# A change to a kernel

A Trainium2 kernel in raw Bass. Each change is traced through the code before it is run; then its result is given, and at the end why.

## The inputs

From the reference program:

~~~python
D_MODEL = 1024
BATCH = 1
SEQ = 1024
DEPTH = 2
DEC_BATCH = 8
DEC_SEQ = 4
PAST_LEN = 1024
PAGE_SIZE = 128
N_MIXERS = 2
N_SWA_LAYERS = (DEPTH + 1) // 2
N_MLA_LAYERS = DEPTH // 2
SWA_HEADS = 16
SWA_KV_HEADS = 4
SWA_GROUP = SWA_HEADS // SWA_KV_HEADS
SWA_HEAD_DIM = 64
WINDOW = 128
SWA_BLOCK = WINDOW
MLA_HEADS = 16
MLA_Q_LORA = 384
MLA_KV_LORA = 256
MLA_NOPE = 64
MLA_ROPE = 32
MLA_V = 64
MLA_Q_BLOCK = 128
ROPE_THETA = 10000.0
N_GROUPS = 8
EXPERTS_PER_GROUP = 8
N_EXPERTS = N_GROUPS * EXPERTS_PER_GROUP
TOP_K = 2
D_EXPERT = 256
MOE_BLOCK = 128
RMS_EPS = 1e-6
NEG_INF = -1e30
kernel_name = 'hybrid_swa_mla_hmoe_step'
~~~

The reference program's inputs, by name, type and shape:

~~~text
x_prompt: float32 [1, 1024, 1024]
x_sample: float32 [8, 4, 1024]
cache_swa_k: float32 [1, 8, 128, 4, 64]
cache_swa_v: float32 [1, 8, 128, 4, 64]
cache_mla_latent: float32 [1, 80, 128, 256]
cache_mla_krope: float32 [1, 80, 128, 32]
page_table: int32 [8, 8]
norm_attn: float32 [2, 1024]
norm_ffn: float32 [2, 1024]
norm_final: float32 [1024]
swa_w_qkv: float32 [1, 1024, 1536]
swa_b_qkv: float32 [1, 1536]
swa_sinks: float32 [1, 16]
swa_w_o: float32 [1, 1024, 1024]
swa_b_o: float32 [1, 1024]
mla_w_dqkv: float32 [1, 1024, 672]
mla_norm_q: float32 [1, 384]
mla_norm_kv: float32 [1, 256]
mla_w_uq: float32 [1, 384, 1536]
mla_w_uk: float32 [1, 256, 16, 64]
mla_w_uv: float32 [1, 256, 16, 64]
mla_w_o: float32 [1, 1024, 1024]
moe_w_group: float32 [2, 1024, 8]
moe_b_group: float32 [2, 8]
moe_w_expert: float32 [2, 1024, 64]
moe_b_expert: float32 [2, 64]
moe_w_gate: float32 [2, 64, 1024, 256]
moe_w_up: float32 [2, 64, 1024, 256]
moe_w_down: float32 [2, 64, 256, 1024]
~~~

## The kernel

This version passes the check below. Parts that the changes do not touch are left out, as marked.

~~~python
from contextlib import ExitStack
import numpy as np
import concourse.bass as bass
from concourse import mybir
F32 = mybir.dt.float32
I32 = mybir.dt.int32
ACT = mybir.ActivationFunctionType
ALU = mybir.AluOpType
AX = mybir.AxisListType
P = 128
D = 1024
SEQ = 1024
NB = 8
NT = 4
NS = NB * NT
PT = SEQ // P
TILES = PT + 1
ROWS = TILES * P
KC = D // P
HEADS = 16
KVH = 4
GRP = HEADS // KVH
HD = 64
# ... lines 24 to 28 left out
NOPE = 64
ROPE = 32
QD = NOPE + ROPE
# ... lines 32 to 55 left out
    first = np.where(ok & (k >= WIN), -dist, NEG)
    sb = np.zeros((P, WIN + NT))
# ... lines 58 to 62 left out
    causal = np.where(np.arange(P)[None, :] <= q, 0.0, NEG)
# ... lines 64 to 87 left out
def over_tiles(eng, body):
    body(0, 0, False)
    body(1, 1, False)
    with eng.Fori(2, PT - 1, 2) as t:
        body(t, 0, False)
        body(t + 1, 1, False)
    body(PT, 0, True)
def nth(t, s):
    return (t - s + 2) * 8
def wait_if(eng, sem, n):
    if not isinstance(n, int) or n > 0:
        eng.wait_ge(sem, n)
# ... lines 100 to 102 left out
class Chain:
    def __init__(self, eng, sem, per_tile=0):
        self.eng, self.sem, self.per_tile, self.base, self.n = eng, sem, per_tile, 0, 0
    def tile(self, t):
        self.base, self.n = t * self.per_tile, 0
    def link(self, ins):
        self.n += 1
        ins.then_inc(self.sem, 1)
        self.eng.wait_ge(self.sem, self.base + self.n)
# ... lines 112 to 115 left out
class Phase:
# ... lines 117 to 123 left out
    def sb(self, name, shape, dt=F32):
        return self.stack.enter_context(self.nc.sbuf_tensor(self.tag + name, shape, dt))
    def ps(self, name, shape, dt=F32):
        return self.stack.enter_context(self.nc.psum_tensor(self.tag + name, shape, dt))
    def sem(self, name):
        self.taken.append(self.nc.alloc_semaphore(self.tag + name))
        return self.taken[-1]
    def sems(self, name, n):
        return [self.sem(f"{name}{i}") for i in range(n)]
# ... lines 133 to 158 left out
    ident = cst["ident"]
    PAIRS = HEADS // 2
# ... lines 161 to 165 left out
        bias = c.sb("bias", [P, QKV])
# ... lines 167 to 170 left out
        ps_t = c.ps("ps_t", [P, D])
        ps_q = c.ps("ps_q", [P, 2, 512])
        ps_s = c.ps("ps_s", [P, 2, 2, 2 * WIN])
        ps_p = c.ps("ps_p", [P, 4, P])
        ps_o = c.ps("ps_o", [P, HEADS // 2, HD])
# ... lines 176 to 185 left out
            qT = c.sb("qT", [P, KC, P])
            kT = c.sb("kT", [P, 2, KVH, P])
            s = c.sb("s", [P, 2, 2, 2 * WIN])
            p = c.sb("p", [P, 2, 2, 2 * WIN])
            pT = c.sb("pT", [P, 2, 4, P])
            nm, den, tmp, esink = (c.sb(n, [P, HEADS]) for n in ("nm", "den", "tmp", "esink"))
            w_in, small_in = c.sems("w_in", 3), c.sem("small_in")
            x_in = c.sems("x_in", 2)
# ... lines 194 to 197 left out
            s_made, s_done, p_done = c.sem("s_made"), c.sem("s_done"), c.sem("p_done")
            pT_made, pT_done, o_made, o_done = (c.sem(n) for n in ("pT_made", "pT_done", "o_made", "o_done"))
            es_in, es_done = c.sem("es_in"), c.sem("es_done")
            chain, kv_out = c.sem("chain"), c.sem("kv_out")
# ... lines 202 to 251 left out
                    def exps(i):
                        n = PAIRS * t + i
                        eng.wait_ge(s_done, n + 1)
                        wait_if(eng, pT_made, n - 1)
                        if i % 4 == 0:
                            wait_if(eng, o_done, 2 * t + i // 4 - 1)
                        for j in range(2):
                            hh = head(i, j)
                            ins = eng.activation(p[:, i % 2, j, :], s[:, i % 2, j, :], ACT.Exp,
                                                 bias=nm[:, hh:hh + 1], accum_out=den[:, hh:hh + 1])
                            ins.then_inc(p_done, 1)
# ... lines 263 to 386 left out
                    def scores(i):
                        wait_if(eng, s_done, PAIRS * t + i - 1)
                        g = i // 2
                        a = HD * (i % 2)
                        for j in range(2):
                            for b, which in enumerate((1 - sl, sl)):
                                ins = eng.matmul(ps_s[:, i % 2, j, WIN * b:WIN * b + WIN], qT[a:a + HD, 2 * g + j, :],
                                                 kT[a:a + HD, which, g, :], start=True, stop=True)
                        ins.then_inc(s_made, 1)
                    def turn(i):
                        n = PAIRS * t + i
                        eng.wait_ge(p_done, 2 * n + 2)
                        wait_if(eng, pT_done, n)
                        for j in range(2):
                            for b in range(2):
                                ins = eng.transpose(ps_p[:, 2 * j + b, :], p[:, i % 2, j, WIN * b:WIN * b + WIN], ident[:])
                        ins.then_inc(pT_made, 1)
# ... lines 404 to 432 left out
def swa_sample_attention(nc, io, dram, cst, o_all, stack, q, kv, sink, ps_t, ps_q, ps_s, ps_p, ps_o):
    ident = cst["ident"]
    NK = WIN + NT
    with ExitStack() as inner:
# ... lines 437 to 440 left out
        bias = c.sb("bias", [P, NK])
        sinkr = c.sb("sinkr", [P, 1])
        qs = c.sb("qs", [HD, NB, KVH, 32])
        kT = c.sb("kT", [HD, NB, KVH, NK])
        s = c.sb("s", [P, NB, NK])
        nm, den, es, rden = (c.sb(n, [P, NB]) for n in ("nm", "den", "es", "rden"))
        pT = c.sb("pT", [P, NB, P])
        pnT = c.sb("pnT", [NT, NB, P])
        o = c.sb("o", [P, NB, HD])
        cache_in, vn_in, sink_in, outs, o_out, o_in = (c.sem(n) for n in ("cache_in", "vn_in", "sink_in", "outs", "o_out", "o_in"))
        cleared, turned, copied, q_made, q_done, made, done = (c.sem(n) for n in ("cleared", "turned", "copied", "q_made", "q_done", "made", "done"))
        s_made, s_added, chain, exped = c.sem("s_made"), c.sem("s_added"), c.sem("chain"), c.sem("exped")
# ... lines 453 to 534 left out
        def _(eng):
# ... lines 536 to 569 left out
            for b in range(NB):
                for g in range(KVH):
                    r = slice(32 * g, 32 * g + 32)
# ... lines 573 to 579 stand in the diff
        c = Phase(nc, stack, f"c{layer}_")
# ... lines 581 to 583 left out
        b_out = c.sb("b_out", [P, D])
# ... lines 585 to 602 stand in the diff
        block = stack.enter_context(nc.Block())
# ... lines 604 to 626 stand in the diff
            eng.dma_start(wr[:, :, NG:], io["moe_w_expert"][layer].rearrange("(p c) n -> p c n", c=KC)).then_inc(small_in, 16)
            eng.dma_start(gain[:], io["norm_ffn"][layer:layer + 1, :].partition_broadcast(P)).then_inc(small_in, 16)
            eng.dma_start(b_r[:, 0:NG], io["moe_b_group"][layer:layer + 1, :].partition_broadcast(P)).then_inc(small_in, 16)
            eng.dma_start(b_r[:, NG:], io["moe_b_expert"][layer:layer + 1, :].partition_broadcast(P)).then_inc(small_in, 16)
            if layer == 0:
                eng.dma_start(b_out[:], b_o.partition_broadcast(P)).then_inc(small_in, 16)
            def oT_out(t):
                eng.wait_ge(oT_made, t + 1)
                eng.copy(oT[:], ps_t[:].rearrange("p (c j) -> p c j", c=KC)).then_inc(oT_done, 1)
# ... lines 636 to 646 stand in the diff
                wait_if(eng, sq_done, t)
                eng.activation(junk[:], x1[:, sl, :], ACT.Square, accum_out=ss[:, sl, :]).then_inc(sq_done, 1)
                eng.wait_ge(ms_done, t + 1)
# ... lines 650 to 656 stand in the diff
                eng.wait_ge(h_out[sl], nth(PT - sl, sl) if sl == 0 else nth(PT - 1, 1))
        @block.gpsimd
        def _(eng):
            if layer == 0:
                eng.wait_ge(small_in, 96)
# ... lines 662 to 668 stand in the diff
            eng.wait_ge(small_in, 96 if layer == 0 else 80)
            def logits(t):
                eng.wait_ge(r_made, t + 1)
                eng.tensor_tensor(lg[:, t, :], ps_r[:, 0:NG + NE], b_r[:], ALU.add).then_inc(r_done, 1)
            def body(t, sl, last):
                ch.tile(t)
                if layer == 0:
# ... lines 676 to 682 stand in the diff
                eng.tensor_tensor(x1[:, sl, :], ps_y[:].rearrange("p a b -> p (a b)"), x[:, sl, :], ALU.add).then_inc(x1_done, 1)
                eng.wait_ge(sq_done, t + 1)
# ... lines 685 to 706 stand in the diff
                wait_if(eng, hT_done, t)
                for k in range(KC):
                    ins = eng.transpose(ps_h[:, P * k:P * k + P], h[:, sl, P * k:P * k + P], ident[:])
                ins.then_inc(hT_made, 1)
            def route(t):
                eng.wait_ge(hT_done, t + 1)
                wait_if(eng, r_done, t)
# ... lines 714 to 739 stand in the diff
    ident = cst["ident"]
    with ExitStack() as stack:
        c = Phase(nc, stack, f"m{layer}_")
# ... lines 743 to 757 left out
        ps_y = c.ps("ps_y", [P, 2, 512])
# ... lines 759 to 779 left out
        with ExitStack() as inner:
# ... lines 781 to 805 left out
                r.sem(n) for n in ("chain", "exp_in", "exp_done", "oh_in", "cum_made", "tbl_in", "tbl_made"))
# ... lines 807 to 820 left out
            def _(eng):
                eng.wait_ge(oh_in, 1)
                for n, (a, b) in enumerate(((0, 5), (5, T + 1))):
                    width = (b - a) * NE
# ... lines 825 to 941 left out
        with ExitStack() as inner:
# ... lines 943 to 1069 left out
            def _(eng):
                def turn(k):
                    eng.wait_ge(xg_in[k % 3], 16 * (k // 3) + 16)
                    if k:
                        eng.wait_ge(xT_done, k)
                    for i in range(KC):
                        ins = eng.transpose(ps_x[:, P * i:P * i + P], xg[:, k % 3, P * i:P * i + P], ident[:])
                    ins.then_inc(xT_made, 1)
# ... lines 1078 to 1121 left out
                for first, end in ((0, EARLY), (EARLY, EPAIRS)):
# ... lines 1123 to 1127 left out
                    for k in range(first, end):
# ... lines 1129 to 1137 left out
                        if k + 1 < end:
                            turn(k + 1)
                        if k > first:
# ... lines 1141 to 1147 stand in the diff
        w = c.sb("w", [P, KC, DQ])
        wq = c.sb("wq", [P, 3, HEADS * QD])
# ... lines 1150 to 1163 left out
        t4 = c.sb("t4", [P, 4, HEADS, ROPE // 2])
        q = c.sb("q", [P, HEADS, QD])
        qT = c.sb("qT", [QD, HEADS, P])
        ps_t = c.ps("ps_t", [P, D])
# ... lines 1168 to 1174 stand in the diff
         cT_made, cT_done, q_made, q_done, qr_done, qT_made, qT_done, chain) = (c.sem(n) for n in (
             "x2_done", "sq_done", "ms_done", "rms_done", "h_done", "hT_made", "hT_done", "a_made", "a_done", "sq2_done", "ms2_done",
             "rms2_done", "c_done", "cT_made", "cT_done", "q_made", "q_done", "qr_done", "qT_made", "qT_done", "chain"))
# ... lines 1178 to 1180 left out
        def _(eng):
            ys = dram["expert_rows"].rearrange("(t p k) d -> t p k d", p=P, k=2)
            def load(t, sl):
                eng.dma_start(x[:, sl, :], rows("x_ffn")[t]).then_inc(x_in[sl], 16)
                eng.dma_start(yr[:, sl], ys[t]).then_inc(x_in[sl], 16)
            load(0, 0)
            for k in range(KC):
                eng.dma_start(w[:, k, :], io["mla_w_dqkv"][0].rearrange("(p c) n -> p c n", c=KC)[:, k, :]).then_inc(w_in, 16)
# ... lines 1189 to 1194 stand in the diff
                eng.wait_ge(h_done, t - 1)
# ... lines 1196 to 1201 stand in the diff
            rot = io["o_mla_krope_prompt"][0, 0].rearrange("(t p) d -> t p d", p=P)
            def body(t, sl, last):
                eng.wait_ge(c_done, t + 1)
                if last:
                    eng.dma_start(io["o_mla_latent_sample"][0].rearrange("b t d -> (b t) d"), ckv[0:NS, sl, :]).then_inc(c_out[sl], 16)
                    eng.dma_start(io["o_mla_krope_sample"][0].rearrange("b t d -> (b t) d"), kr[0:NS, sl, :]).then_inc(c_out[sl], 16)
                else:
                    eng.dma_start(lat[t], ckv[:, sl, :]).then_inc(c_out[sl], 16)
                    eng.dma_start(rot[t], kr[:, sl, :]).then_inc(c_out[sl], 16)
# ... lines 1211 to 1274 left out
        def _(eng):
            NORM, LATE, ROT = 2, 4 + 6, 6
# ... lines 1277 to 1305 left out
            PER = LATE + NORM + ROT
# ... lines 1307 to 1331 left out
        def _(eng):
# ... lines 1333 to 1380 left out
                        eng.wait_ge(hT_done, t + 2)
                    q_turn(t - 1)
# ... lines 1383 to 1499 stand in the diff
                for n in range(2):
                    for k in range(2):
# ... lines 1502 to 1563 stand in the diff
    with ExitStack() as stack:
# ... lines 1565 to 1578 left out
        causal = c.sb("causal", [R, NT])
        p = c.sb("p", [R, SEQ + NT])
        sn = c.sb("sn", [R, NT])
        nm, den, rden = (c.sb(n, [R, 3]) for n in ("nm", "den", "rden"))
        pT = c.sb("pT", [P, PAGES, R])
        pnT = c.sb("pnT", [NT, R])
        ol = c.sb("ol", [R, KVL])
        olT = c.sb("olT", [P, 2, HEADS, NB, NT])
        ps_a = c.ps("ps_a", [P, D])
        ps_s = c.ps("ps_s", [P, SEQ])
        ps_n = c.ps("ps_n", [P, 512])
        ps_p = c.ps("ps_p", [P, 512])
        ps_o = c.ps("ps_o", [P, 512])
        ps_u = c.ps("ps_u", [P, 512])
        table_in, small_in, page_in = c.sem("table_in"), c.sem("small_in"), c.sems("page_in", 3)
# ... lines 1594 to 1611 left out
        def _(eng):
# ... lines 1613 to 1625 left out
            for b in range(NB):
# ... lines 1627 to 1632 left out
                eng.activation(p[:, 0:SEQ], ps_s[0:R, :], ACT.Exp, bias=nm[:, 2:3], scale=SC, accum_out=den[:, 0:1]).then_inc(p_done, 1)
                eng.activation(p[:, SEQ:], sn[:], ACT.Exp, bias=nm[:, 2:3], scale=SC, accum_out=den[:, 1:2]).then_inc(p_done, 1)
# ... lines 1635 to 1641 stand in the diff
                eng.wait_ge(wT_made, r + 1)
                eng.tensor_copy(w_ukT[:, 4 * r:4 * r + 4].rearrange("p h c j -> p (h c j)"), ps_a[0:NOPE, :]).then_inc(wT_done, 1)
# ... lines 1644 to 1649 left out
            for b in range(NB):
# ... lines 1651 to 1667 left out
                eng.wait_ge(o_made, b + 1)
                eng.tensor_scalar(ol[:], ps_o[0:R, 0:KVL], rden[:, 1:2], None, ALU.mult).then_inc(o_done, 1)
                eng.wait_ge(oT_made, b + 1)
# ... lines 1671 to 1677 stand in the diff
            for r in range(4):
# ... lines 1679 to 1703 left out
            for b in range(NB):
# ... lines 1705 to 1735 left out
                ins.then_inc(o_made, 1)
                eng.wait_ge(o_done, b + 1)
                for k in range(2):
# ... lines 1739 to 1748 stand in the diff
        c = Phase(nc, stack, "f_")
# ... lines 1750 to 1755 left out
        small_in, chain = c.sem("small_in"), c.sem("chain")
        x_in, stored = c.sems("x_in", 2), c.sems("stored", 2)
        x3_done, sq_done, ms_done, rms_done, y_done = (c.sem(n) for n in ("x3_done", "sq_done", "ms_done", "rms_done", "y_done"))
# ... lines 1759 to 1764 left out
            def body(t, sl, last):
                wait_if(eng, y_done, t - 1)
                eng.dma_start(x[:, sl, :], rows[t]).then_inc(x_in[sl], 16)
                eng.dma_start(yr[:, sl], ys[t]).then_inc(x_in[sl], 16)
# ... lines 1769 to 1772 left out
            def body(t, sl, last):
                eng.wait_ge(x3_done, t + 1)
                wait_if(eng, sq_done, t)
                eng.activation(junk[:], x[:, sl, :], ACT.Square, accum_out=ss[:, sl, :]).then_inc(sq_done, 1)
                eng.wait_ge(ms_done, t + 1)
                eng.activation(rms[:, sl, :], ms[:, sl, :], ACT.Sqrt).then_inc(rms_done, 1)
                eng.wait_ge(y_done, t + 1)
                if last:
                    eng.dma_start(io["o_y_sample"].rearrange("b t d -> (b t) d"), out[0:NS, sl, :]).then_inc(stored[sl], 16)
                else:
                    eng.dma_start(prompt[t], out[:, sl, :]).then_inc(stored[sl], 16)
# ... lines 1784 to 1813 left out
def build(nc, io):
    dram = {
        "x0": nc.dram_tensor("x0", (P, D), F32).ap(),
        "x_attn": nc.dram_tensor("x_attn", (ROWS, D), F32).ap(),
        "x_ffn": nc.dram_tensor("x_ffn", (ROWS, D), F32).ap(),
        "normed": nc.dram_tensor("normed", (ROWS, D), F32).ap(),
        "expert_rows": nc.dram_tensor("expert_rows", (2 * ROWS, D), F32).ap(),
        "q_heads": nc.dram_tensor("q_heads", (HEADS, QD, ROWS), F32).ap(),
        "o_sample": nc.dram_tensor("o_sample", (NB, NT, HEADS, HD), F32).ap(),
    }
    with ExitStack() as stack:
        c = Phase(nc, stack, "")
        cst = {
            "ident": c.sb("ident", [P, P]), "before": c.sb("before", [P, P]), "iota": c.sb("iota", [P, P]),
            "ones": c.sb("ones", [P, P]), "causal": c.sb("causal", [P, P]),
            "rope": c.sb("rope", [P, TILES, 2, ROPE // 2]), "valid": c.sb("valid", [P, TILES]),
            "aid": c.sb("aid", [P, TILES]), "rank": c.sb("rank", [P, EPG]),
        }
        lg = c.sb("lg", [P, TILES, NG + NE])
        gates = c.sb("gates", [P, 2, TILES])
        setup_phase(nc, io, dram, cst)
# ... lines 1835 to 1852 stand in the diff
    "x_prompt", "x_sample", "cache_swa_k", "cache_swa_v", "cache_mla_latent", "cache_mla_krope", "page_table",
    "norm_attn", "norm_ffn", "norm_final", "swa_w_qkv", "swa_b_qkv", "swa_sinks", "swa_w_o", "swa_b_o",
    "mla_w_dqkv", "mla_norm_q", "mla_norm_kv", "mla_w_uq", "mla_w_uk", "mla_w_uv", "mla_w_o",
# ... lines 1856 to 1863 left out
    io = {}
    for name, a in arrays.items():
        io[name] = nc.dram_tensor(name, a.shape, mybir.dt.from_np(a.dtype), kind="ExternalInput").ap()
    for name, shape in OUTPUTS:
        io[name] = nc.dram_tensor(name, shape, F32, kind="ExternalOutput").ap()
# ... lines 1869 to 1871 left out
~~~

## The check

Each version is built for the chip and then run in the instruction-level simulator with its race detector on. The run must end, and the outputs must be finite and agree with the reference within bounds. A version can fail by a data race, a semaphore race, a deadlock, NaN or inf, wrong values, a read of memory that it has not written, or a refusal by the build. The simulator fills memory that was never written with NaN and refuses most reads of bytes that still belong to an earlier tile.

## Change 1, to the kernel above

~~~diff
--- before.py
+++ after.py
@@ -573,7 +573,7 @@
                     eng.matmul(ps_o[r, b, :], pT[:, b, r], vc[:, b, HD * g:HD * g + HD], start=True, stop=False)
                     ins = eng.matmul(ps_o[r, b, :], pnT[:, b, r], vn[:, b, HD * g:HD * g + HD], start=False, stop=True)
             ins.then_inc(s_made, 1)
-def output_projection_phase(nc, io, dram, cst, layer, o_all, lg):
+def output_projection_phase(nc, io, dram, cst, layer, o_all, lg, turned):
     ident = cst["ident"]
     w_o, b_o = (io["swa_w_o"], io["swa_b_o"]) if layer == 0 else (io["mla_w_o"], None)
     with ExitStack() as stack:
@@ -585,18 +585,17 @@
         b_r = c.sb("b_r", [P, NG + NE])
         x = c.sb("x", [P, 2, D])
         x1 = c.sb("x1", [P, 2, D])
-        o = c.sb("o", [P, 2, D])
         junk = c.sb("junk", [P, D])
         ss, ms, rms, rstd = (c.sb(n, [P, 2, 1]) for n in ("ss", "ms", "rms", "rstd"))
         h = c.sb("h", [P, 2, D])
-        oT = c.sb("oT", [P, KC, P])
+        oT = None if turned else c.sb("oT", [P, KC, P])
         hT = c.sb("hT", [P, KC, P])
-        ps_t = c.ps("ps_t", [P, D])
+        ps_t = None if turned else c.ps("ps_t", [P, D])
         ps_y = c.ps("ps_y", [P, 2, 512])
         ps_h = c.ps("ps_h", [P, D])
         ps_r = c.ps("ps_r", [P, 512])
         w_in, small_in = c.sems("w_in", 2), c.sem("small_in")
-        x_in, o_in, x1_out, h_out = c.sems("x_in", 2), c.sems("o_in", 2), c.sems("x1_out", 2), c.sems("h_out", 2)
+        x_in, x1_out, h_out = c.sems("x_in", 2), c.sems("x1_out", 2), c.sems("h_out", 2)
         (oT_made, oT_done, y_made, biased, x1_done, sq_done, ms_done, rms_done, h_done, hT_made, hT_done, r_made, r_done,
          chain) = (c.sem(n) for n in ("oT_made", "oT_done", "y_made", "biased", "x1_done", "sq_done", "ms_done", "rms_done",
                                       "h_done", "hT_made", "hT_done", "r_made", "r_done", "chain"))
@@ -604,23 +603,24 @@
         rows = lambda name: dram[name].rearrange("(t p) d -> t p d", p=P)
         prompt = io["x_prompt"][0].rearrange("(t p) d -> t p d", p=P)
         NSMALL = 4 + (layer == 0)
+        def each_tile(body):
+            for t in range(TILES):
+                body(t, t % 2, t == PT)
         @block.sync
         def _(eng):
             def body(t, sl, last):
-                if isinstance(t, int) and t == 1:
+                if t == 1:
                     for n in range(2):
                         for k in range(0, KC, 2):
                             cols = slice(512 * n, 512 * n + 512)
                             eng.dma_start(w[:, k:k + 2, cols], w_o[0].rearrange("(c p) n -> p c n", p=P)[:, k:k + 2, cols]).then_inc(w_in[n], 16)
-                wait_if(eng, oT_made, t - 1)
-                eng.dma_start(o[:, sl, :], o_all[:, t, :]).then_inc(o_in[sl], 16)
                 wait_if(eng, x1_done, t - 1)
                 if layer:
                     src = rows("x_attn")[t]
                 else:
                     src = dram["x0"] if last else prompt[t]
                 eng.dma_start(x[:, sl, :], src).then_inc(x_in[sl], 16)
-            over_tiles(eng, body)
+            each_tile(body)
         @block.scalar
         def _(eng):
             eng.dma_start(wr[:, :, 0:NG], io["moe_w_group"][layer].rearrange("(p c) n -> p c n", c=KC)).then_inc(small_in, 16)
@@ -636,11 +636,12 @@
             def hT_out(t):
                 eng.wait_ge(hT_made, t + 1)
                 eng.copy(hT[:], ps_h[:].rearrange("p (c j) -> p c j", c=KC)).then_inc(hT_done, 1)
-            oT_out(0)
+            if not turned:
+                oT_out(0)
             def body(t, sl, last):
-                if not isinstance(t, int) or t > 0:
+                if t:
                     hT_out(t - 1)
-                if not last:
+                if not last and not turned:
                     oT_out(t + 1)
                 eng.wait_ge(x1_done, t + 1)
                 eng.dma_start(rows("x_ffn")[t], x1[:, sl, :]).then_inc(x1_out[sl], 16)
@@ -650,7 +651,7 @@
                 eng.activation(rms[:, sl, :], ms[:, sl, :], ACT.Sqrt).then_inc(rms_done, 1)
                 eng.wait_ge(h_done, t + 1)
                 eng.dma_start(rows("normed")[t], h[:, sl, :]).then_inc(h_out[sl], 16)
-            over_tiles(eng, body)
+            each_tile(body)
             hT_out(PT)
             for sl in range(2):
                 eng.wait_ge(x1_out[sl], nth(PT - sl, sl) if sl == 0 else nth(PT - 1, 1))
@@ -662,7 +663,7 @@
                 def body(t, sl, last):
                     eng.wait_ge(x_in[sl], nth(t, sl))
                     eng.tensor_tensor(x[:, sl, :], x[:, sl, :], b_out[:], ALU.add).then_inc(biased, 1)
-                over_tiles(eng, body)
+                each_tile(body)
         @block.vector
         def _(eng):
             ch = Chain(eng, chain, 1)
@@ -676,7 +677,7 @@
                     eng.wait_ge(biased, t + 1)
                 else:
                     eng.wait_ge(x_in[sl], nth(t, sl))
-                if not (isinstance(t, int) and t < 2):
+                if t >= 2:
                     eng.wait_ge(x1_out[sl], nth(t, sl) - 16)
                     wait_if(eng, sq_done, t - 1)
                 eng.wait_ge(y_made, t + 1)
@@ -685,22 +686,21 @@
                 eng.tensor_scalar(ms[:, sl, :], ss[:, sl, :], 1.0 / D, EPS, ALU.mult, ALU.add).then_inc(ms_done, 1)
                 eng.wait_ge(rms_done, t + 1)
                 ch.link(eng.reciprocal(rstd[:, sl, :], rms[:, sl, :]))
-                if not (isinstance(t, int) and t < 2):
+                if t >= 2:
                     eng.wait_ge(h_out[sl], nth(t, sl) - 16)
                     eng.wait_ge(hT_made, t - 1)
                 eng.scalar_tensor_tensor(out=permuted(h[:, sl, :]), in0=natural(x1[:, sl, :]), scalar=rstd[:, sl, :],
                                          in1=natural(gain[:]), op0=ALU.mult, op1=ALU.mult).then_inc(h_done, 1)
-                if not isinstance(t, int) or t > 0:
+                if t:
                     logits(t - 1)
-            over_tiles(eng, body)
+            each_tile(body)
             logits(PT)
         @block.tensor
         def _(eng):
-            def o_turn(t, sl):
-                eng.wait_ge(o_in[sl], nth(t, sl))
+            def o_turn(t):
                 wait_if(eng, oT_done, t)
                 for k in range(KC):
-                    ins = eng.transpose(ps_t[:, P * k:P * k + P], o[:, sl, P * k:P * k + P], ident[:])
+                    ins = eng.transpose(ps_t[:, P * k:P * k + P], o_all[:, t, P * k:P * k + P], ident[:])
                 ins.then_inc(oT_made, 1)
             def h_turn(t, sl):
                 eng.wait_ge(h_done, t + 1)
@@ -714,26 +714,29 @@
                 for k in range(KC):
                     ins = eng.matmul(ps_r[:, 0:NG + NE], hT[:, k, :], wr[:, k, :], start=k == 0, stop=k == KC - 1)
                 ins.then_inc(r_made, 1)
-            o_turn(0, 0)
+            if not turned:
+                o_turn(0)
             def body(t, sl, last):
-                first = isinstance(t, int) and t == 0
-                eng.wait_ge(oT_done, t + 1)
+                first = t == 0
+                if not turned:
+                    eng.wait_ge(oT_done, t + 1)
                 wait_if(eng, x1_done, t)
                 for n in range(2):
                     if first:
                         eng.wait_ge(w_in[n], 16 * (KC // 2))
                     for k in range(KC):
-                        ins = eng.matmul(ps_y[:, n, :], oT[:, k, :], w[:, k, 512 * n:512 * n + 512], start=k == 0, stop=k == KC - 1)
+                        o_now = o_all[:, k, P * t:P * t + P] if turned else oT[:, k, :]
+                        ins = eng.matmul(ps_y[:, n, :], o_now, w[:, k, 512 * n:512 * n + 512], start=k == 0, stop=k == KC - 1)
                     if n == 0 and not first:
                         h_turn(t - 1, 1 - sl)
                 ins.then_inc(y_made, 1)
-                if not last:
-                    o_turn(t + 1, 1 - sl)
+                if not last and not turned:
+                    o_turn(t + 1)
                 if first:
                     eng.wait_ge(small_in, 96 if layer == 0 else 80)
                 else:
                     route(t - 1)
-            over_tiles(eng, body)
+            each_tile(body)
             h_turn(PT, 0)
             route(PT)
 def moe_phase(nc, io, dram, cst, layer, lg, gates):
@@ -1141,7 +1144,7 @@
                             down_pair(k - 1)
                     h_turn(end - 1)
                     down_pair(end - 1)
-def mla_projection_phase(nc, io, dram, cst, gates, cT, krT, c_sample):
+def mla_projection_phase(nc, io, dram, cst, gates, cT, krT, c_sample, w_uv):
     ident = cst["ident"]
     with ExitStack() as stack:
         c = Phase(nc, stack, "p_")
@@ -1168,7 +1171,7 @@
         ps_q = c.ps("ps_q", [P, 3, 512])
         ps_c = c.ps("ps_c", [P, 512])
         ps_k = c.ps("ps_k", [P, 512])
-        w_in, wq_in, small_in = c.sem("w_in"), c.sem("wq_in"), c.sem("small_in")
+        w_in, wq_in, wv_in, small_in = c.sem("w_in"), c.sem("wq_in"), c.sem("wv_in"), c.sem("small_in")
         x_in, c_out = c.sems("x_in", 2), c.sems("c_out", 2)
         x2_out, qT_out = c.sems("x2_out", 2), c.sem("qT_out")
         (x2_done, sq_done, ms_done, rms_done, h_done, hT_made, hT_done, a_made, a_done, sq2_done, ms2_done, rms2_done, c_done,
@@ -1189,6 +1192,7 @@
             load(1, 1)
             for k in range(3):
                 eng.dma_start(wq[:, k, :], io["mla_w_uq"][0].rearrange("(c p) n -> p c n", p=P)[:, k, :]).then_inc(wq_in, 16)
+            eng.dma_start(w_uv[:], io["mla_w_uv"][0].rearrange("(c p) h d -> p c (h d)", p=P)).then_inc(wv_in, 16)
             def body(t, sl, last):
                 if isinstance(t, int) and t < 2:
                     return
@@ -1196,6 +1200,7 @@
                 eng.wait_ge(x2_out[sl], nth(t, sl) - 16)
                 load(t, sl)
             over_tiles(eng, body)
+            eng.wait_ge(wv_in, 16)
         @block.gpsimd
         def _(eng):
             lat = io["o_mla_latent_prompt"][0, 0].rearrange("(t p) d -> t p d", p=P)
@@ -1383,117 +1388,157 @@
             over_tiles(eng, body)
             queries(PT)
             q_turn(PT)
-def mla_prompt_phase(nc, io, dram, cst, cT, krT, o_all, w_uv):
-    ORDER = list(range(PT - 1, -1, -1))
+def mla_prompt_phase(nc, io, dram, cst, cT, krT, oT_all, w_uv):
+    GROUPS = ((7, 0, 6, 1), (5, 2, 4, 3))
+    PLACE = {6: 0, 7: 1, 0: 2, 1: 3, 2: 0, 3: 1, 4: 2, 5: 3}
+    UNITS = [(g, n, s) for g in range(2) for n in GROUPS[g] for s in range(2)]
+    NU = len(UNITS)
+    PAIRS = HEADS // 2
+    RD_AT, KEYS_AT = (9, 1), 11
     ident = cst["ident"]
     SC = float(QD) ** -0.5
+    def blocks(n):
+        if n >= 6:
+            return slice(n - 6, n - 6 + 2 * n + 1, 2)
+        if n <= 1:
+            return slice(16 + n, 16 + 3 * n + 1, 2)
+        return slice(n - 2, n - 2 + 4 * n + 1, 4)
+    def products(g):
+        if g:
+            return [[(4 * t + max(0, t - 2), 4 * t + 4, max(0, t - 2), t == 0, t == PT - 3)] for t in range(6)]
+        steps = [[(2 * t, 2 * t + 2, 0, t == 0, False)] for t in range(7)]
+        steps[0].append((16, 18, 2, False, False))
+        steps[1].append((19, 20, 3, False, False))
+        steps.append([(15, 16, 1, False, True)])
+        return [steps[0], steps[1], steps[2] + steps[3], steps[4], steps[5], steps[6] + steps[7]]
     with ExitStack() as stack:
         c = Phase(nc, stack, "h_")
         v = c.sb("v", [P, PT, HEADS * HD])
-        qT = c.sb("qT", [QD, 2, SEQ])
-        kT = c.sb("kT", [QD, 2, SEQ])
-        wk = c.sb("wk", [P, 2, 2, NOPE])
+        qT = c.sb("qT", [QD, 2, 2, SEQ])
+        kT = c.sb("kT", [QD, 2, 2, SEQ])
+        wk = c.sb("wk", [P, 2, HEADS * NOPE])
         p = c.sb("p", [P, 2, SEQ])
-        pT = c.sb("pT", [P, 2, PT, P])
-        nm = c.sb("nm", [P, 2, PT])
-        den = c.sb("den", [P, PT])
-        rden = c.sb("rden", [P, PT])
+        pT = [c.sb("pT0", [P, 2, 20, P]), c.sb("pT1", [P, 2, 24, P])]
+        nm = c.sb("nm", [P, 2, NU])
+        den = c.sb("den", [P, 2, 4, 2])
+        rden = c.sb("rden", [P, 2, 4, 2])
+        rdw = c.sb("rdw", [P, 2, 4, 2, HD])
+        rdB = c.sb("rdB", [P, 2, 512])
         ps_s = c.ps("ps_s", [P, 2, SEQ])
         ps_p = c.ps("ps_p", [P, SEQ])
-        ps_o = c.ps("ps_o", [P, PT, HD])
-        wv_in, rot_in = c.sem("wv_in"), c.sem("rot_in")
+        ps_o = c.ps("ps_o", [P, 2, 512])
+        wk_in, rot_in = c.sem("wk_in"), c.sem("rot_in")
         q_in = c.sems("q_in", 2)
-        (v_made, v_done, kn_made, kn_done, s_made, masked, nm_done, p_done, pT_made, pT_done, o_made, o_done, den_used, chain) = (
-            c.sem(n) for n in ("v_made", "v_done", "kn_made", "kn_done", "s_made", "masked", "nm_done", "p_done", "pT_made",
-                               "pT_done", "o_made", "o_done", "den_used", "chain"))
+        (v_made, v_done, kn_made, kn_done, s_made, nm_done, p_done, pT_made, pT_done, rden_done, rd_made, rd_done, chain) = (
+            c.sem(n) for n in ("v_made", "v_done", "kn_made", "kn_done", "s_made", "nm_done", "p_done", "pT_made",
+                               "pT_done", "rden_done", "rd_made", "rd_done", "chain"))
+        o_made, o_done = c.sems("o_made", 2), c.sems("o_done", 2)
         block = stack.enter_context(nc.Block())
-        def over_heads(eng, body):
-            body(0, 0, False)
-            body(1, 1, False)
-            with eng.Fori(2, HEADS - 3, 2) as hh:
-                body(hh, 0, False)
-                body(hh + 1, 1, False)
-            body(HEADS - 2, 0, False)
-            body(HEADS - 1, 1, True)
         @block.sync
         def _(eng):
-            eng.dma_start(w_uv[:], io["mla_w_uv"][0].rearrange("(c p) h d -> p c (h d)", p=P)).then_inc(wv_in, 16)
-            for sl in range(2):
-                eng.dma_start(kT[NOPE:QD, sl, :], krT[NOPE:QD, 0:SEQ]).then_inc(rot_in, 16)
-            def body(hh, sl, last):
-                if not (isinstance(hh, int) and hh < 2):
-                    eng.wait_ge(o_made, hh - 1)
-                eng.dma_start(qT[:, sl, :], dram["q_heads"][hh][:, 0:SEQ]).then_inc(q_in[sl], 16)
-                eng.dma_start(wk[:, sl], io["mla_w_uk"][0].rearrange("(c p) h d -> h p c d", p=P)[hh]).then_inc(q_in[sl], 16)
-            over_heads(eng, body)
+            eng.dma_start(wk[:], io["mla_w_uk"][0].rearrange("(c p) h d -> p c (h d)", p=P)).then_inc(wk_in, 16)
+            for b in range(2):
+                for s in range(2):
+                    eng.dma_start(kT[NOPE:QD, b, s, :], krT[NOPE:QD, 0:SEQ]).then_inc(rot_in, 16)
+            for cc in range(PAIRS):
+                if cc >= 2:
+                    eng.wait_ge(s_made, NU * (cc - 1))
+                eng.dma_start(qT[:, cc % 2], dram["q_heads"][2 * cc:2 * cc + 2, :, 0:SEQ].rearrange("h d s -> d h s")).then_inc(q_in[cc % 2], 16)
         @block.scalar
         def _(eng):
             for t in range(PT):
                 eng.wait_ge(v_made, t + 1)
                 eng.copy(v[:, t, :], ps_s[:, t % 2, :]).then_inc(v_done, 1)
-            def keys_out(hh, sl):
-                eng.wait_ge(kn_made, hh + 1)
-                eng.copy(kT[0:NOPE, sl, :], ps_p[0:NOPE, :]).then_inc(kn_done, 1)
-            keys_out(0, 0)
-            def body(hh, sl, last):
-                for i in range(PT):
-                    n = ORDER[i]
-                    m = PT * hh + i
-                    width = P * (n + 1)
-                    eng.wait_ge(nm_done, m + 1)
-                    wait_if(eng, pT_made, m - 1)
-                    if i == 0:
-                        wait_if(eng, den_used, hh)
-                    eng.activation(p[:, i % 2, 0:width], ps_s[:, i % 2, 0:width], ACT.Exp, bias=nm[:, 1, n:n + 1], scale=SC,
-                                   accum_out=den[:, n:n + 1]).then_inc(p_done, 1)
-                    if i == PT // 2 and not last:
-                        keys_out(hh + 1, 1 - sl)
-                    if n < 4:
-                        continue
-                    eng.wait_ge(pT_made, m + 1)
-                    eng.copy(pT[:, i % 2, 0:n + 1, :], ps_p[:, 0:width].rearrange("p (t j) -> p t j", j=P)).then_inc(pT_done, 1)
-            over_heads(eng, body)
+            def keys_out(cc):
+                eng.wait_ge(kn_made, cc + 1)
+                eng.copy(kT[0:NOPE, cc % 2, 0, :], ps_p[0:NOPE, :]).then_inc(kn_done, 1)
+            def exps(m):
+                g, n, s = UNITS[m % NU]
+                width = P * (n + 1)
+                eng.wait_ge(nm_done, m + 1)
+                if m >= 2:
+                    eng.wait_ge(pT_made, m - 1)
+                if m % 8 == 0 and m >= NU:
+                    eng.wait_ge(rden_done, m // 8 - 1)
+                eng.activation(p[:, m % 2, 0:width], ps_s[:, m % 2, 0:width], ACT.Exp, bias=nm[:, 1, m % NU:m % NU + 1], scale=SC,
+                               accum_out=den[:, g, PLACE[n], s:s + 1]).then_inc(p_done, 1)
+            def probs_out(m):
+                g, n, s = UNITS[m % NU]
+                if n < 4:
+                    return
+                eng.wait_ge(pT_made, m + 1)
+                wait_if(eng, o_made[g], m // NU)
+                eng.copy(pT[g][:, s, blocks(n), :], ps_p[:, 0:P * n + P].rearrange("p (t j) -> p t j", j=P)).then_inc(pT_done, 1)
+            def recips_out(r):
+                eng.wait_ge(rd_made, r + 1)
+                if r >= 2:
+                    eng.wait_ge(o_done[r % 2], r // 2)
+                eng.copy(rdB[:, r % 2, :], ps_p[:, 0:512]).then_inc(rd_done, 1)
+            keys_out(0)
+            for m in range(NU * PAIRS):
+                cc, u = m // NU, m % NU
+                exps(m)
+                if u == KEYS_AT + 2 and cc + 1 < PAIRS:
+                    keys_out(cc + 1)
+                if m:
+                    probs_out(m - 1)
+                if u == RD_AT[0] + 1:
+                    recips_out(2 * cc)
+                if u == RD_AT[1] + 1 and cc:
+                    recips_out(2 * cc - 1)
+            probs_out(NU * PAIRS - 1)
+            recips_out(2 * PAIRS - 1)
         @block.vector
         def _(eng):
-            PER = PT + 1
-            ch = Chain(eng, chain, PER)
-            def rows_out(hh):
-                eng.wait_ge(o_made, hh + 1)
-                eng.tensor_tensor(o_all[:, 0:PT, bass.ds(hh * HD, HD)], ps_o[:], rden[:].unsqueeze(2).to_broadcast([P, PT, HD]),
-                                  ALU.mult).then_inc(o_done, 1)
-            def body(hh, sl, last):
-                ch.tile(hh)
-                def probs_out(i):
-                    n = ORDER[i]
-                    if n >= 4:
-                        return
-                    width = P * (n + 1)
-                    eng.wait_ge(pT_made, PT * hh + i + 1)
-                    eng.tensor_copy(pT[:, i % 2, 0:n + 1, :], ps_p[:, 0:width].rearrange("p (t j) -> p t j", j=P)).then_inc(pT_done, 1)
-                for i in range(PT):
-                    n = ORDER[i]
-                    m = PT * hh + i
-                    width = P * (n + 1)
-                    eng.wait_ge(s_made, m + 1)
-                    eng.tensor_tensor(ps_s[:, i % 2, P * n:width], ps_s[:, i % 2, P * n:width], cst["causal"][:], ALU.add).then_inc(masked, 1)
-                    eng.wait_ge(masked, m + 1)
-                    if i == 0:
-                        wait_if(eng, p_done, m)
-                    ch.link(eng.tensor_reduce(nm[:, 0, n:n + 1], ps_s[:, i % 2, 0:width], AX.X, ALU.max, negate=True))
-                    eng.tensor_scalar(nm[:, 1, n:n + 1], nm[:, 0, n:n + 1], SC, None, ALU.mult).then_inc(nm_done, 1)
-                    if i:
-                        probs_out(i - 1)
-                    if i == 1 and not (isinstance(hh, int) and hh == 0):
-                        rows_out(hh - 1)
-                probs_out(PT - 1)
-                eng.wait_ge(p_done, PT * hh + PT)
-                ch.link(eng.reciprocal(rden[:], den[:]))
-                eng.sem_inc(den_used, 1)
-            over_heads(eng, body)
-            rows_out(HEADS - 1)
+            ch = Chain(eng, chain)
+            def keys_out(cc):
+                eng.wait_ge(kn_made, cc + 1)
+                eng.tensor_copy(kT[0:NOPE, cc % 2, 1, :], ps_p[NOPE:P, :]).then_inc(kn_done, 1)
+            def probs_out(m):
+                g, n, s = UNITS[m % NU]
+                if n >= 4:
+                    return
+                eng.wait_ge(pT_made, m + 1)
+                wait_if(eng, o_made[g], m // NU)
+                eng.tensor_copy(pT[g][:, s, blocks(n), :], ps_p[:, 0:P * n + P].rearrange("p (t j) -> p t j", j=P)).then_inc(pT_done, 1)
+            def recips(r):
+                eng.wait_ge(p_done, 8 * r + 8)
+                wait_if(eng, rd_made, r - 1)
+                ch.link(eng.reciprocal(rden[:, r % 2], den[:, r % 2]))
+                eng.tensor_copy(rdw[:, r % 2], rden[:, r % 2].unsqueeze(3).to_broadcast([P, 4, 2, HD])).then_inc(rden_done, 1)
+            def rows_out(r):
+                cc, g = r // 2, r % 2
+                eng.wait_ge(rd_done, r + 1)
+                eng.wait_ge(o_made[g], cc + 1)
+                if g:
+                    eng.tensor_tensor(oT_all[:, cc, 2 * P:6 * P], ps_o[:, 1, :], rdB[:, 1, :], ALU.mult).then_inc(o_done[1], 1)
+                else:
+                    ch.link(eng.tensor_tensor(oT_all[:, cc, 6 * P:SEQ], ps_o[:, 0, 0:2 * P], rdB[:, 0, 0:2 * P], ALU.mult))
+                    eng.tensor_tensor(oT_all[:, cc, 0:2 * P], ps_o[:, 0, 2 * P:], rdB[:, 0, 2 * P:], ALU.mult).then_inc(o_done[0], 1)
+            keys_out(0)
+            for m in range(NU * PAIRS):
+                cc, u = m // NU, m % NU
+                g, n, s = UNITS[u]
+                width = P * (n + 1)
+                eng.wait_ge(s_made, m + 1)
+                ch.link(eng.tensor_tensor(ps_s[:, m % 2, P * n:width], ps_s[:, m % 2, P * n:width], cst["causal"][:], ALU.add))
+                ch.link(eng.tensor_reduce(nm[:, 0, u:u + 1], ps_s[:, m % 2, 0:width], AX.X, ALU.max, negate=True))
+                eng.tensor_scalar(nm[:, 1, u:u + 1], nm[:, 0, u:u + 1], SC, None, ALU.mult).then_inc(nm_done, 1)
+                if u == KEYS_AT + 2 and cc + 1 < PAIRS:
+                    keys_out(cc + 1)
+                if m:
+                    probs_out(m - 1)
+                if m and u % 8 == 0:
+                    recips(m // 8 - 1)
+                if u == NU - 1:
+                    rows_out(2 * cc)
+                if u == 7 and cc:
+                    rows_out(2 * cc - 1)
+            probs_out(NU * PAIRS - 1)
+            recips(2 * PAIRS - 1)
+            rows_out(2 * PAIRS - 1)
         @block.tensor
         def _(eng):
-            eng.wait_ge(wv_in, 16)
             for t in range(PT):
                 if t >= 2:
                     eng.wait_ge(v_done, t - 1)
@@ -1502,62 +1547,91 @@
                         ins = eng.matmul(ps_s[:, t % 2, 512 * n:512 * n + 512], cT[:, k, P * t:P * t + P], w_uv[:, k, 512 * n:512 * n + 512],
                                          start=k == 0, stop=k == 1)
                 ins.then_inc(v_made, 1)
-            def keys(hh, sl):
-                eng.wait_ge(q_in[sl], 2 * nth(hh, sl))
+            def keys(cc):
                 for n in range(2):
                     for k in range(2):
-                        ins = eng.matmul(ps_p[0:NOPE, 512 * n:512 * n + 512], wk[:, sl, k, :], cT[:, k, 512 * n:512 * n + 512],
+                        ins = eng.matmul(ps_p[:, 512 * n:512 * n + 512], wk[:, k, P * cc:P * cc + P], cT[:, k, 512 * n:512 * n + 512],
                                          start=k == 0, stop=k == 1)
                 ins.then_inc(kn_made, 1)
-            keys(0, 0)
-            eng.wait_ge(rot_in, 32)
-            eng.wait_ge(v_done, PT)
-            def scores(hh, sl, i):
-                n = ORDER[i]
-                m = PT * hh + i
-                wait_if(eng, p_done, m - 1)
+            def scores(m):
+                cc, u = m // NU, m % NU
+                g, n, s = UNITS[u]
+                if u == 0:
+                    eng.wait_ge(q_in[cc % 2], 16 * (cc // 2) + 16)
+                    eng.wait_ge(kn_done, 2 * cc + 2)
+                if m >= 2:
+                    eng.wait_ge(p_done, m - 1)
                 for a in range(0, P * (n + 1), 512):
                     b = min(a + 512, P * (n + 1))
-                    ins = eng.matmul(ps_s[:, i % 2, a:b], qT[:, sl, P * n:P * n + P], kT[:, sl, a:b], start=True, stop=True)
+                    ins = eng.matmul(ps_s[:, m % 2, a:b], qT[:, cc % 2, s, P * n:P * n + P], kT[:, cc % 2, s, a:b], start=True, stop=True)
                 ins.then_inc(s_made, 1)
-            eng.wait_ge(kn_done, 1)
-            scores(0, 0, 0)
-            scores(0, 0, 1)
-            def body(hh, sl, last):
-                def turn(i):
-                    n = ORDER[i]
-                    m = PT * hh + i
-                    eng.wait_ge(p_done, m + 1)
-                    wait_if(eng, pT_done, m)
-                    for t in range(n + 1):
-                        ins = eng.transpose(ps_p[:, P * t:P * t + P], p[:, i % 2, P * t:P * t + P], ident[:])
-                    ins.then_inc(pT_made, 1)
-                def values(i):
-                    n = ORDER[i]
-                    eng.wait_ge(pT_done, PT * hh + i + 1)
-                    if i == 0:
-                        wait_if(eng, o_done, hh)
-                    for t in range(n + 1):
-                        ins = eng.matmul(ps_o[:, n, :], pT[:, i % 2, t, :], v[:, t, bass.ds(hh * HD, HD)], start=t == 0, stop=t == n)
-                    if i == PT - 1:
-                        ins.then_inc(o_made, 1)
-                for i in range(PT):
-                    early = i == PT // 2 and not last
-                    if early:
-                        eng.wait_ge(pT_done, PT * hh + i)
-                        keys(hh + 1, 1 - sl)
-                        values(i - 1)
-                        eng.wait_ge(kn_done, hh + 2)
-                    turn(i)
-                    if i + 2 < PT:
-                        scores(hh, sl, i + 2)
-                    elif not last:
-                        scores(hh + 1, 1 - sl, i + 2 - PT)
-                    if i and not early:
-                        values(i - 1)
-                values(PT - 1)
-            over_heads(eng, body)
-def mla_sample_phase(nc, io, dram, cst, cT, krT, c_sample, o_all, w_uv):
+            def turn(m):
+                g, n, s = UNITS[m % NU]
+                eng.wait_ge(p_done, m + 1)
+                for t in range(n + 1):
+                    ins = eng.transpose(ps_p[:, P * t:P * t + P], p[:, m % 2, P * t:P * t + P], ident[:])
+                ins.then_inc(pT_made, 1)
+            def recips_turn(r):
+                eng.wait_ge(rden_done, r + 1)
+                for i in range(4):
+                    ins = eng.transpose(ps_p[:, P * i:P * i + P], rdw[:, r % 2, i].rearrange("p s d -> p (s d)"), ident[:])
+                ins.then_inc(rd_made, 1)
+            def values(r, i):
+                cc, g = r // 2, r % 2
+                if i == 0:
+                    eng.wait_ge(pT_done, 8 * r + 8)
+                    wait_if(eng, o_done[g], cc)
+                steps = products(g)
+                t = {0: (0, 1, 2, 4, 5, 6), 1: (0, 1, 2, 3, 4, 5)}[g][i]
+                for n, (a, b, at, start, stop) in enumerate(steps[i]):
+                    key = t
+                    if g == 0:
+                        key = a // 2 if a < 16 else (a - 16) // 2
+                    for s in range(2):
+                        h0 = HD * (2 * cc + s)
+                        ins = eng.matmul(ps_o[HD * s:HD * s + HD, g, P * at:P * (at + b - a)], v[:, key, h0:h0 + HD],
+                                         pT[g][:, s, a:b, :], start=start, stop=stop)
+                if i == 5:
+                    ins.then_inc(o_made[g], 1)
+            eng.wait_ge(wk_in, 16)
+            keys(0)
+            eng.wait_ge(rot_in, 64)
+            eng.wait_ge(v_done, PT)
+            scores(0)
+            scores(1)
+            for m in range(NU * PAIRS):
+                cc, u = m // NU, m % NU
+                r = m // 8 - 1
+                after_keys = u == KEYS_AT + 1 and cc + 1 < PAIRS
+                after_rd = u == RD_AT[0] + 1 or (u == RD_AT[1] + 1 and cc)
+                special = after_keys or after_rd
+                if special:
+                    if r >= 0 and u % 8 < 6:
+                        values(r, u % 8)
+                    if m + 2 < NU * PAIRS:
+                        scores(m + 2)
+                    if after_keys:
+                        eng.wait_ge(kn_done, 2 * cc + 4)
+                    if after_rd:
+                        eng.wait_ge(rd_done, 2 * cc + 1 if u == RD_AT[0] + 1 else 2 * cc)
+                eng.wait_ge(pT_done, m)
+                turn(m)
+                if not special:
+                    if m + 2 < NU * PAIRS:
+                        scores(m + 2)
+                    if r >= 0 and u % 8 < 6:
+                        values(r, u % 8)
+                if u == RD_AT[0] or (u == RD_AT[1] and cc):
+                    eng.wait_ge(pT_done, m + 1)
+                    recips_turn(r)
+                if u == KEYS_AT and cc + 1 < PAIRS:
+                    eng.wait_ge(pT_done, m + 1)
+                    keys(cc + 1)
+            eng.wait_ge(pT_done, NU * PAIRS)
+            recips_turn(2 * PAIRS - 1)
+            for i in range(6):
+                values(2 * PAIRS - 1, i)
+def mla_sample_phase(nc, io, dram, cst, cT, krT, c_sample, oT_all, w_uv):
     ident = cst["ident"]
     SC = float(QD) ** -0.5
     R = HEADS * NT
@@ -1635,7 +1709,7 @@
         @block.vector
         def _(eng):
             ch = Chain(eng, chain)
-            ch.link(eng.memset(o_all[:, PT, :], 0.0))
+            ch.link(eng.memset(oT_all[:, :, SEQ + NS:], 0.0))
             eng.wait_ge(small_in, 16 * (5 + NB))
             ch.link(eng.tensor_copy(qrb[:].rearrange("p b h t -> p h b t"), qr[:].rearrange("p h (b t) -> p h b t", b=NB)))
             for r in range(4):
@@ -1671,7 +1745,7 @@
                 for k in range(2):
                     eng.tensor_copy(olT[:, k, :, b, :], ps_u[:, R * k:R * k + R].rearrange("p (h t) -> p h t", h=HEADS)).then_inc(oT_done, 1)
             eng.wait_ge(y_made, 1)
-            eng.tensor_copy(o_all[0:NS, PT, :], ps_a[0:NS, :]).then_inc(y_done, 1)
+            eng.tensor_copy(oT_all[:, :, SEQ:SEQ + NS], ps_a[:, 0:HEADS // 2 * NS].rearrange("p (c r) -> p c r", r=NS)).then_inc(y_done, 1)
         @block.tensor
         def _(eng):
             eng.wait_ge(small_in, 16 * (5 + NB))
@@ -1739,10 +1813,12 @@
                     ins = eng.transpose(ps_u[:, R * k:R * k + R], ol[:, P * k:P * k + P], ident[0:R, 0:R])
                 ins.then_inc(oT_made, 1)
             eng.wait_ge(oT_done, 2 * NB)
-            for hh in range(HEADS):
+            for cc in range(HEADS // 2):
                 for k in range(2):
-                    ins = eng.matmul(ps_a[0:NS, HD * hh:HD * hh + HD], olT[:, k, hh].rearrange("p b t -> p (b t)"),
-                                     w_uv[:, k, HD * hh:HD * hh + HD], start=k == 0, stop=k == 1)
+                    for s in range(2):
+                        hh = 2 * cc + s
+                        ins = eng.matmul(ps_a[HD * s:HD * s + HD, NS * cc:NS * cc + NS], w_uv[:, k, HD * hh:HD * hh + HD],
+                                         olT[:, k, hh].rearrange("p b t -> p (b t)"), start=k == 0, stop=k == 1)
             ins.then_inc(y_made, 1)
 def final_phase(nc, io, dram, cst, gates):
     with ExitStack() as stack:
@@ -1835,18 +1911,18 @@
         with ExitStack() as attn:
             o_all = attn.enter_context(nc.sbuf_tensor("o_all0", [P, TILES, D], F32))
             swa_attention_phase(nc, io, dram, cst, o_all)
-            output_projection_phase(nc, io, dram, cst, 0, o_all, lg)
+            output_projection_phase(nc, io, dram, cst, 0, o_all, lg, False)
         moe_phase(nc, io, dram, cst, 0, lg, gates)
         with ExitStack() as attn:
-            o_all = attn.enter_context(nc.sbuf_tensor("o_all1", [P, TILES, D], F32))
+            oT_all = attn.enter_context(nc.sbuf_tensor("oT_all1", [P, KC, ROWS], F32))
             with ExitStack() as lat:
                 a = lambda n, sh: lat.enter_context(nc.sbuf_tensor(n, sh, F32))
                 cT, krT, c_sample = a("cT", [P, 2, ROWS]), a("krT", [QD, ROWS]), a("c_sample", [NS, KVL])
                 w_uv = a("w_uv", [P, 2, HEADS * HD])
-                mla_projection_phase(nc, io, dram, cst, gates, cT, krT, c_sample)
-                mla_prompt_phase(nc, io, dram, cst, cT, krT, o_all, w_uv)
-                mla_sample_phase(nc, io, dram, cst, cT, krT, c_sample, o_all, w_uv)
-            output_projection_phase(nc, io, dram, cst, 1, o_all, lg)
+                mla_projection_phase(nc, io, dram, cst, gates, cT, krT, c_sample, w_uv)
+                mla_prompt_phase(nc, io, dram, cst, cT, krT, oT_all, w_uv)
+                mla_sample_phase(nc, io, dram, cst, cT, krT, c_sample, oT_all, w_uv)
+            output_projection_phase(nc, io, dram, cst, 1, oT_all, lg, True)
         moe_phase(nc, io, dram, cst, 1, lg, gates)
         final_phase(nc, io, dram, cst, gates)
 INPUTS = [
~~~

### Trace

1. Hunks, in order.
- Output projection: gains `turned`; `o` and `o_in` are removed; `oT`, `ps_t` exist only for layer 0; loops are unrolled by `each_tile`; `o_turn` reads `o_all` directly; layer 1 uses `o_all[:, k, P*t:P*t+P]` as stationary operand.
- MLA projection: loads `w_uv` on new `wv_in`, waited at the end of the sync block.
- MLA prompt: rewritten for head pairs, 16 units per pair; new `pT[0]` (20 blocks), `pT[1]` (24), `rdw`, `rdB`; `ps_o` [P,2,512]; `ps_p` is shared by `turn`, `keys`, `recips_turn`.
- MLA sample: memset, final matmuls and copy into `oT_all`.
- `build`: `oT_all1` [P, KC, ROWS].

2. Output projection. `nth(t, sl)` gives 16 at t=0 and t=1, 32 at t=2, 80 at t=8: one DMA per slot per visit, unchanged. `o_turn(t)` keeps `wait_if(oT_done, t)` for `ps_t`. `o_all` comes from an earlier phase, and the removed DMA read it with no wait at t=0; the phase-end code is left out. With `turned`, `ps_y` is still guarded by `wait_if(x1_done, t)`.

3. Space. PSUM: `ps_s` 4 banks, `ps_p` 2, `ps_o` 2, total 8. SBUF per partition in KiB: v 32, qT 16, kT 16, wk 8, p 8, pT 20+24, rdw 4, rdB 4 = 132; outer oT_all 36, cT 9, krT 4.5, c_sample 1, w_uv 8 = 58.5; constants and `lg` about 6.5. About 197 against about 208: it fits.

4. Block layout. Group 0: block 2t holds query tile 6 and 2t+1 tile 7 for key t. n=6 gives slice(0,13,2), 7 blocks; n=7 gives slice(1,16,2), 8 blocks; n=0 gives 16; n=1 gives 17 and 19. Blocks 14 and 18 are never written. Are they read? Products read (0..14), (16,18), (19,20), (15,16): neither is touched. `key` is a//2 for a<16 (15 gives 7), 0 for a=16, 1 for a=19; `at` 0,1,2,3 agrees with `PLACE`. Group 1: block 4t+(n-2); n=5 gives slice(3,24,4). At t=3 products read 13..15, at t=5 only 23; tile 2 (keys 0..2) is never read past block 8.

5. Accumulation flags. In group 0 the step (16,18,2,False,False) has no start. The Trainium skill, PSUM — Partial Sum Buffer, states that a first matmul clears the written-bits of its whole bank in the quadrants it writes, and a later one overwrites where the bit is clear. (0,2,0,start) for s=0 and s=1 clears the bank on partitions 0-63 and 64-127, so columns 256..511 are overwritten first, then (19,20,3) adds. The sample matmuls run k=0 (both s), then k=1, before the next cc starts; the groups of s lie in different quadrants.

6. Shared `ps_p`, pair 0. `keys(0)` is read by both `keys_out(0)`; `scores(0)` waits `kn_done` 2 before `turn(0)`. `turn(m)` waits `pT_done >= m`. Can two engines' increments meet that wait differently? Copy m needs `pT_made` m+1, which needs `pT_done` m, so the increments are serial. After m=9 `recips_turn(0)` waits `pT_done` 10; at m=10 `rd_done` 1 precedes `turn(10)`. At m=17 `recips_turn(1)`, at m=18 `rd_done >= 2`. After m=11 `keys(1)` waits `pT_done` 12; m=12 waits `kn_done` 4.

7. Bank question on `keys_out`: scalar reads `ps_p[0:NOPE, :]` and vector reads `ps_p[NOPE:P, :]` with no order between them. Same banks, quadrants 0-1 against 2-3; the same PSUM page reports different quadrants of one bank running clean. The vector copy moves partitions 64..127 to 0..63; the VectorE page models outputs and inputs with differing start quadrants, and only one input is involved.

8. Deadlock test at m=12, u = KEYS_AT+1. The tensor engine runs `values(0,4)`, `scores(14)`, then waits `kn_done` 4. `scores(14)` needs `p_done` 13, that is `exps(12)`, reached by scalar after `probs_out(10)`. Scalar at m=12 does `probs_out(11)`: unit 11 is n=2, so vector copies it at its m=12, after `s_made` 13 (issued at m=10). `keys_out(1)` comes at m=13 after `exps(13)`, which needs `nm_done` 14 (`scores(13)`, issued at m=11 before `keys`) and `pT_made` 12. `probs_out(12)` follows `keys_out`, so no cycle forms.

9. Deadlock test at m=9/10. `recips(0)` on vector at m=8 needs `p_done` 8 only. Scalar m=10: `exps(10)` needs `scores(10)` (issued m=8) and `pT_made` 9; `probs_out(9)` must precede `recips_turn(0)` and does come before `recips_out(0)`. For r=2 at m=26, `o_done[0] >= 1` comes from `rows_out(0)` at m=15, needing `o_made[0]` from `values(0,5)` at m=13. `rows_out(1)` at m=23 needs `values(1,5)` at m=21. `probs_out(16)` waits `o_made[0]` 1 (m=13); `probs_out(24)` waits `o_made[1]` 1 (m=21). The tail: `recips(15)`, `recips_turn(15)`, six `values(15,i)` needing `o_done[1]` 7 from m=119. All waits are met.

10. Reuse of small buffers. `nm[:,1,u]` is rewritten at m+16 after `s_made` m+17, which followed `p_done` m+15. `nm[:,0,u]` is read by an unlinked `tensor_scalar`; the chain `nm_done`, `exps`, `scores` orders its rewrite. `den[:, g]`: `exps(16)` waits `rden_done` 1, `exps(24)` waits 2. `rden` and `rdw` at r=2: `rd_made >= 1` follows `rden_done` 1. `rdB` waits `o_done[r%2] >= r//2`. `values(r,0)` waits `pT_done` 8r+8 and `o_done[g]` cc. `p[:, m%2]` waits `pT_made` m-1; `ps_s` waits `p_done` m-1, and `v_done` 8 first.

11. `qT` and `kT` slots. The load of cc=2 waits `s_made` 16, all scores of pair 0, so each `q_in` has one DMA in flight. `keys_out(cc+1)` overwrites slot (cc+1)%2, last read by pair cc-1's scores, which complete before the `keys` matmul that raises `kn_made`; the Trainium skill, TensorE: Matmul & The Clock Gate, states matmuls finish in program order. `rot_in` 64 counts four DMAs in full.

12. Values. The transpose of `rdw[:, r%2, i]` as (s d) puts head s on partitions 64s.., query on columns, matching `ps_o`. `oT_all[:, cc]` partition 64s+d is feature 128cc+p, the `(c p)` order of `w`. Columns: tiles 6,7,0,1 and 2..5 from `rows_out`, 1024..1055 from the sample copy, 1056.. from the memset: all 1152 are written.

13. Forecast. No printed line shows an unmet wait, an unwritten read or a wrong index. The riskiest new access is `turn(12)` writing `ps_p` after two engines read the keys, closed by `eng.wait_ge(kn_done, 2 * cc + 4)`; next are the unstarted matmuls of step 5 and the quadrant-split reads of step 7. The version is expected to pass.

Verdict before the run: it passes the check (chance of passing: 66 in 100).

### Result

The version passed the check. It also gave the right result on a Trainium2 chip.

## Why change 1 passed

A near version deadlocked:

~~~text
DeadlockException: Deadlock detected!
simulate(): machine quiescent with 11 timeline(s) still parked — deadlock:
  Core 0: PE waits for ACT, ACT waits for PE.
  The program has branches, so an instruction said to be still to come may never run.
  Core 0: PE is stuck at I-9667 (EventSemaphore, just before kernel.py:1571): h_kn_done (Sem107) is 3 and must be >= 4. ACT I-7778 (TensorCopy, kernel.py:1454) would add 1, but comes 1 instruction after I-7776, where ACT is stuck; 12 more instructions would add to it.
[cut]
~~~

From that version to this one:

~~~diff
--- before.py
+++ after.py
@@ -1479,4 +1479,6 @@
                 cc, u = m // NU, m % NU
                 exps(m)
+                if u == KEYS_AT + 2 and cc + 1 < PAIRS:
+                    keys_out(cc + 1)
                 if m:
                     probs_out(m - 1)
@@ -1485,6 +1487,5 @@
                 if u == RD_AT[1] + 1 and cc:
                     recips_out(2 * cc - 1)
-                if u == KEYS_AT + 2 and cc + 1 < PAIRS:
-                    keys_out(cc + 1)
+            probs_out(NU * PAIRS - 1)
             recips_out(2 * PAIRS - 1)
         @block.vector
@@ -1524,10 +1525,10 @@
                 ch.link(eng.tensor_reduce(nm[:, 0, u:u + 1], ps_s[:, m % 2, 0:width], AX.X, ALU.max, negate=True))
                 eng.tensor_scalar(nm[:, 1, u:u + 1], nm[:, 0, u:u + 1], SC, None, ALU.mult).then_inc(nm_done, 1)
+                if u == KEYS_AT + 2 and cc + 1 < PAIRS:
+                    keys_out(cc + 1)
                 if m:
                     probs_out(m - 1)
                 if m and u % 8 == 0:
                     recips(m // 8 - 1)
-                if u == KEYS_AT + 2 and cc + 1 < PAIRS:
-                    keys_out(cc + 1)
                 if u == NU - 1:
                     rows_out(2 * cc)
~~~

The change has three writers of `ps_p` on the tensor engine (`turn`, `keys`, `recips_turn`), so each engine's order of copies out of it is the weakest place. At m=12 (u = KEYS_AT+1) the tensor engine runs `eng.wait_ge(kn_done, 2 * cc + 4)` before `turn(12)`, and `turn(12)` is what brings `pT_made` to 13. Unit 12 has n=4, so its copy belongs to the scalar engine: `probs_out(12)` at m=13 starts with `eng.wait_ge(pT_made, m + 1)`. The rule comes from the code: the scalar `keys_out(cc + 1)` must stand before `probs_out(m - 1)` at u = KEYS_AT+2. This version places it directly after `exps(m)`, whose waits (`nm_done` 14, `pT_made` 12) are met without `turn(12)`.

The near version had the call after `probs_out(m - 1)`. Its message gives "PE waits for ACT, ACT waits for PE", with `h_kn_done` at 3 and 4 required. That fits pair 0: two increments from `keys_out(0)`, one from the vector `keys_out(1)`, which was not blocked because the vector `probs_out(12)` returns for `n >= 4`. The missing increment is I-7778, behind I-7776; the message as cut does not name what I-7776 waits for. The code gives it: `kn_made` was already 2, since the vector `keys_out(1)` had run, so the unmet wait just ahead of the scalar `keys_out(1)` is the `pT_made` wait of `probs_out(12)`. The 12 further increments match two each for pairs 2 to 7.

The trace in hindsight. Step 8 decided it: "`probs_out(12)` follows `keys_out`, so no cycle forms" is the order that the near version lacked. Step 13 named the matching wait, `eng.wait_ge(kn_done, 2 * cc + 4)`, though as a guard of `ps_p` and not as the deadlock risk. Step 2 rested on the left-out phase-end code for the order of `o_all`, and step 3 on an estimate for the constants and `lg`; the pass settles both. The right result on the chip supports the unstarted matmuls of step 5, the quadrant-split reads of `ps_p` and the copy from partitions 64..127 to 0..63 in step 7.

To carry over. When an extra producer is slotted into a PSUM buffer that a pipelined loop already reuses, follow the producer's wait for the buffer to be freed to every copy that increments it, and check on each copying engine that this copy is not queued behind a wait for the producer's next instruction.
